# A change to a kernel

A Trainium2 kernel in raw Bass. Each change is traced through the code before it is run; then its result is given, and at the end why.

## The inputs

From the reference program:

~~~python
D_MODEL = 1024
BATCH = 1
SEQ = 512
DEPTH = 1
CHUNK = 64
N_PREV_CHUNKS = 8
BAND_CHUNKS = N_PREV_CHUNKS + 1
N_HEADS = 16
HEAD_DIM = 64
D_ATTN = N_HEADS * HEAD_DIM
D_CONV = D_MODEL
CONV_WIDTH = 3
MAX_REL = 256
D_FF = 4 * D_MODEL
N_BRANCHES = 2
EPS = 1e-6
NEG_INF = -1e30
Q_BLOCK = 128
SB_WIDTH = D_MODEL // 2
SB_HEAD_DIM = 64
SB_HEADS = SB_WIDTH // SB_HEAD_DIM
ML_WIDTH = D_MODEL - SB_WIDTH
ML_HEADS = 4
ML_HEAD_DIM = ML_WIDTH // ML_HEADS
MIX_WIDTH = SB_WIDTH + ML_WIDTH
CONV_WIDTH_2 = 4
IN_SIZES = (SB_WIDTH, SB_WIDTH, SB_WIDTH, 2 * ML_WIDTH, ML_WIDTH, ML_WIDTH, ML_HEADS, ML_HEADS)
IN_WIDTH = 3 * SB_WIDTH + 4 * ML_WIDTH + 2 * ML_HEADS
PEER_HEADS = 8
PEER_NKEYS = 128
PEER_EXPERTS = PEER_NKEYS * PEER_NKEYS
PEER_TOPK = 16
PEER_QDIM = 256
PEER_HALF = PEER_QDIM // 2
PEER_TOKEN_BLOCK = 128
N_MOD = 6
_drawn_inputs = setup_inputs
def setup_inputs(seed=0):
    out = dict(first_inputs(seed))
    for name, value in second_inputs(seed + 1).items():
        if name != "x":
            out[name + "_2"] = value
    return out
def setup_inputs(seed=0):
    import zlib
    import numpy as np
    out = dict(_drawn_inputs(seed))
    spreads = {}
    factors = {'q_norm_g': 7.044,
     'k_norm_g': 8.0,
     'conv_b': 3.798,
     'b_gate': 7.142,
     'g_norm1_2': 7.891,
     'b_igate_2': 64.0,
     'b_fgate_2': 3.47,
     'g_q_sb_2': 8.0,
     'g_k_sb_2': 8.0,
     'g_out_sb_2': 45.507,
     'g_out_ml_2': 29.055,
     'g_norm2_2': 12.988}
    for name, (base, spread) in spreads.items():
        noise = np.random.default_rng([zlib.crc32(name.encode()), seed]).standard_normal(out[name].shape)
        drawn = base * np.exp(spread * noise) if base else spread * noise
        out[name] = __import__('jax').numpy.asarray(drawn.astype(out[name].dtype))
    for name, factor in factors.items():
        out[name] = (out[name] * factor).astype(out[name].dtype)
    return out
~~~

## The kernel

This version passes the check below. Parts that the changes do not touch are left out, as marked.

~~~python
import itertools
from contextlib import ExitStack
import concourse.bass as bass
from concourse import mybir
F32 = mybir.dt.float32
U32 = mybir.dt.uint32
ACT = mybir.ActivationFunctionType
ALU = mybir.AluOpType
AX = mybir.AxisListType
S, D, P = 512, 1024, 128
T, HALVES, TT = 256, 2, 2
KT = D // P
# ... lines 13 to 17 left out
NML, HDML = 4, 128
SBW = NH2 * HD2
PH, NK, TOPK = 8, 128, 16
NSLOT = PH * TOPK
# ... lines 22 to 27 left out
LAX = {"skip_group_check": True}
# ... lines 29 to 58 left out
NO = {b: n for n, b in enumerate(SEQ)}
# ... lines 60 to 70 left out
    return [j for j in range(8 * len(FILL1)) if (KT * (j + 1) - 1) // PER_ITEM == i - 1]
LANE_BANK = (0, 1, 2, 3, 6, 7)
LANE, LANE_NO = [], []
_had = [0] * 6
for _n in range(NB):
    if evacuates(_n) and SEQ[_n][1] == V2:
        _lanes = (5, 4)
    elif evacuates(_n) and SEQ[_n][1] in (VM, OM) + FILL1:
        _lanes = (4, 5)
    elif evacuates(_n):
        _turn = sum(_had[:4]) % 4
        _lanes = (_turn, _turn + 1)
    elif SEQ[_n][1] == DN:
        _turn = sum(_had[:4]) % 4
        _lanes = (_turn, _turn + 1)
    else:
        _lanes = (0, 0)
    LANE.append(_lanes)
    LANE_NO.append(tuple(_had[l] for l in _lanes))
    if evacuates(_n):
        for _l in _lanes:
            _had[_l] += 1
# ... lines 93 to 106 stand in the diff
END_GROUP = [GROUP_OF[NSLOT * t + NSLOT - 1] for t in range(4)]
FINISH_AT = {END_GROUP[t] + 2: t for t in range(3)}
ENTRIES = []
for _g, (_s0, _s1) in enumerate(GROUPS):
    ENTRIES += range(_s0, _s1)
    if _g - 1 in END_GROUP:
        ENTRIES.append(-1 - END_GROUP.index(_g - 1))
ENTRIES.append(-4)
NUV0, NUV1, WIDE = 7, 17, 212
CHANGE = ENTRIES.index(WIDE)
BUF, TIMES, BEFORE = {}, {}, {}
_fills, _held = [0] * NUV1, [None] * NUV1
for _p, _e in enumerate(ENTRIES):
    _r = _p % NUV0 if _p < CHANGE else (_p - CHANGE + NUV0) % NUV1
    _fills[_r] += 1
    BUF[_e], TIMES[_e], BEFORE[_e] = _r, _fills[_r], _held[_r]
    _held[_r] = _e
NO_STEP = ((BG, 1), (BG, 3), (WO, 3), (DN, 11), (DN, 13), (DN, 14), (DN, 15), (WO2, 3))
MORE = (2, 6, 10, 14, 18)
TICKS = [int(hf == 1 and (kind, i) not in NO_STEP) for hf, kind, i in SEQ]
_ends = list(itertools.accumulate(1 + apart for apart in APART))
STEPS = _ends.index(sum(TICKS) + 4 + len(MORE)) + 1
assert GROUPS[STEPS][0] <= FIRST_PE and STEPS < GROUP_OF[15 * TOPK]
# ... lines 130 to 132 left out
ROUTED_AT = [[s1 // TOPK + 1] if s1 % TOPK == 0 and len(ROUTE_TICK) <= s1 // TOPK < 31 else [] for _, s1 in GROUPS]
# ... lines 134 to 136 left out
def late(g):
    return g + 1 < NG and APART[g + 1]
LISTS_OF = {g: [] for g in range(NG)}
_next = 0
for _g in range(STEPS, NG):
    if _next < 32 and GROUPS[_g][1] - GROUPS[STEPS][0] >= LIST_EVERY * _next:
# ... lines 143 to 145 left out
for _it in range(16):
    assert all(2 * _it + 1 not in LISTS_OF[_g] for _g in range(GROUP_OF[15 * TOPK + 16 * _it - 1] + 1, NG))
# ... lines 148 to 150 left out
def build(nc, a, out):
    ctx = ExitStack()
    with ctx:
        def sb(name, shape, dt=F32):
            return ctx.enter_context(nc.sbuf_tensor(name, shape, dt))
        def sem(name):
            return ctx.enter_context(nc.semaphore(name))
# ... lines 158 to 166 left out
        ones_1 = sb("ones_1", [P, T])
        strict = sb("strict", [P, P])
        after = sb("after", [P, 2 * P])
# ... lines 170 to 172 left out
        scr = sb("scr", [P, 4, T])
# ... lines 174 to 193 left out
        experts = sb("experts", [P, 2 * NSLOT], U32)
        gates = sb("gates", [P, 2 * NSLOT])
        h2_tok0 = sb("h2_tok0", [P, TT, D])
        gate2 = sb("gate2", [P, D])
        acc = sb("acc", [P, D])
        top0 = sb("top0", [P, 2, 512])
        onehot = sb("onehot", [P, 512])
# ... lines 201 to 209 left out
        cand = onehot[:, 0:256]
        PS = ctx.enter_context(nc.psum_tensor("PS", [P, 8, 512], F32))
        PSF = PS[:, :, :].rearrange("p b n -> p (b n)")
# ... lines 213 to 215 left out
        def flat(u, width):
            return reg[:, int(u * T):int(u * T) + width]
        def units(u, n):
            return flat(u, n * T).rearrange("p (n t) -> p n t", t=T)
        def rows_of(u, n, width):
            return flat(u, n * width).rearrange("p (n d) -> p n d", d=width)
        X = [units(0, 8), units(64, 8)]
        GA_ = [units(64, 8), units(0, 8)]
        H = units(8, 8)
        PROB = rows_of(72, 4, 512)
        REL = flat(72, 640)[0:NH1, :]
# ... lines 227 to 233 left out
        QS, KS, VS, VL = units(16, 4), units(20, 4), rows_of(24, TT, SBW), rows_of(28, TT, VROW)
        KM, QM = units(32 + E, 4), [units(68, 4), units(36 + E, 4)]
        KV0 = flat(40 + E, int((16 + E) * T))
# ... lines 237 to 242 left out
        def mixed(hf, m):
            return QS[:, m, :] if m < 4 else QM[hf][:, m - 4, :]
        def mixed_tok(hf, m, tt):
            return mixed(hf, m)[:, tt * P:(tt + 1) * P]
        def mixed_bank(hf, m):
            if m % 4 == 3:
                return out_tile(NO[hf, WO2, 1], m // 4)
            bank = 6 + m // 4 if m % 4 < 2 else 4 + m // 4
            return PS[:, bank, T * (m % 2):T * (m % 2) + T]
        QUERY = units(16, 8)
        SCORES = rows_of(24, 2 * PH * TT, NK)
        SUBT = rows_of(56, 16, NK)
        XSTAGE = [rows_of(72, TT, D), rows_of(48, TT, D)]
        H2 = [h2_tok0, rows_of(40, TT, D)]
        TOPV = [top0[:, 0, :], flat(72, 512)]
        TOPI = [top0[:, 1, :].bitcast(U32), flat(74, 512).bitcast(U32)]
        ada_sums = uv0[:, 0, :].rearrange("p (n c) -> p n c", c=BW)
        ada_cols = uv0[:, 1, 0:192]
        fold = uv0[:, 2, 0:32]
        ringf = ring[:, :, :, :].rearrange("p r k n -> p (r k n)")
        UV = [uv0[:, r, :] for r in range(NUV0)] + [ringf[:, r * 2 * D:(r + 1) * 2 * D] for r in range(NRING)]
        UV += [flat(u, 2 * D) for u in (0, 16, 56, 8, 64, 48)]
# ... lines 265 to 270 stand in the diff
        def bias_rows(h):
            return onehot[:, :] if h % 3 == 2 else toep[:, h % 3, :]
        def conv_tile(j):
            return spare[:, j % 4, :]
        def ncausal(hf):
            return 384 + 512 * hf
        def sb_bufs(hf):
            n = ncausal(hf)
            neg, z0, z1, a0, a1 = (flat(u, n) for u in SBB[hf])
            return neg, [z0, z1], [a0, a1, scr[:, :, :].rearrange("p a t -> p (a t)")[:, 0:n]]
        def causal(hf, kt):
            if kt == 2 * hf + 1:
                return slice(T * kt, T * kt + P), slice(P, T)
            return slice(T * kt, T * kt + T), slice(0, T)
        def causal_block(hf, kt, tt):
            at, qs = causal(hf, kt)
            return slice(at.start + tt * P - qs.start, at.start + tt * P - qs.start + P)
        def col(name, k=0):
            return par[:, COLS[name] + k:COLS[name] + k + 1]
        w_loaded = [sem(f"w_loaded{r}") for r in range(NRING)]
# ... lines 291 to 296 stand in the diff
        sq_done, ms_done, rt_done, rr_done, hb_done, hn_done = (sem(n) for n in (
            "sq_done", "ms_done", "rt_done", "rr_done", "hb_done", "hn_done"))
        halved, carried, conv_head, conv_a, conv_b = (sem(n) for n in ("halved", "carried", "conv_head", "conv_a", "conv_b"))
        toep_loaded = [sem(f"toep_loaded{b}") for b in range(3)]
        corner = sem("corner")
        rel_loaded, rel_turned, rel_stored, q_turned = (sem(n) for n in (
            "rel_loaded", "rel_turned", "rel_stored", "q_turned"))
        s_mm, s_max, s_exp, s_rinv, s_norm, p_xpose, p_copy, pv_mm, y_done = (sem(n) for n in (
            "s_mm", "s_max", "s_exp", "s_rinv", "s_norm", "p_xpose", "p_copy", "pv_mm", "y_done"))
        merge_a, merged_done, relu_sq = sem("merge_a"), sem("merged_done"), sem("relu_sq")
        silu_done, ada_acc, ada_turned, ada_folded, fold_built, ada_mm, mod_done, gain_done = (sem(n) for n in (
            "silu_done", "ada_acc", "ada_turned", "ada_folded", "fold_built", "ada_mm", "mod_done", "gain_done"))
        conv_first, conv2, tanh_qk, silu_qk, om_tanh, om_done, kv_stored, kv_loaded = (sem(n) for n in (
            "conv_first", "conv2", "tanh_qk", "silu_qk", "om_tanh", "om_done", "kv_stored", "kv_loaded"))
        gate_mm, gate_act, gate_row, b_xpose, b_copy, ones_col = (sem(n) for n in (
            "gate_mm", "gate_act", "gate_row", "b_xpose", "b_copy", "ones_col"))
        neg_done, z_mm, z_in, sb_ln, sb_sp, r_mm, sb_arg, sb_exp, y_mm, y2_copy = (sem(n) for n in (
            "neg_done", "z_mm", "z_in", "sb_ln", "sb_sp", "r_mm", "sb_arg", "sb_exp", "y_mm", "y2_copy"))
        ml_qk, ml_bc, ml_arg, ml_exp, ml_p, ml_mm, ml_abs, ml_max, ml_rec, ml_y, ml_sq = (sem(n) for n in (
            "ml_qk", "ml_bc", "ml_arg", "ml_exp", "ml_p", "ml_mm", "ml_abs", "ml_max", "ml_rec", "ml_y", "ml_sq"))
        y2_sum, y2_log, y2_root, y2_norm, y2_xpose, mix_sb = (sem(n) for n in (
            "y2_sum", "y2_log", "y2_root", "y2_norm", "y2_xpose", "mix_sb"))
        ml_log, ml_root, ml_norm, ml_xpose, mix_ml = (sem(n) for n in (
            "ml_log", "ml_root", "ml_norm", "ml_xpose", "mix_ml"))
        sub_loaded, sc_mm, sc_done, top_done, tok_xpose, tok_copy, x_stored = (sem(n) for n in (
            "sub_loaded", "sc_mm", "sc_done", "top_done", "tok_xpose", "tok_copy", "x_stored"))
        cand_done, best_done, gate_arg, gate_exp, gate_inv, gated, picked, routed = (sem(n) for n in (
            "cand_done", "best_done", "gate_arg", "gate_exp", "gate_inv", "gated", "picked", "routed"))
        dot_done, gelu_done, coef_done, diag_done, moe_mm, acc_done, fin_a, fin_b, stored = (sem(n) for n in (
            "dot_done", "gelu_done", "coef_done", "diag_done", "moe_mm", "acc_done", "fin_a", "fin_b", "stored"))
        stored_last = sem("stored_last")
        uv_in = [sem(f"uv_in{r}") for r in range(NUV1)]
# ... lines 329 to 344 left out
        def consumed(eng, e):
            if e < 0:
                eng.wait_ge(stored, 16 * -e)
            elif on_pe(e):
                eng.wait_ge(moe_mm, PE_NO[e] + 1)
            else:
                eng.wait_ge(acc_done, e + 1 - PE_NO[e])
        block = ctx.enter_context(nc.Block())
        @block.sync
        def _(sp):
# ... lines 355 to 384 left out
            for n in range(NB):
# ... lines 386 to 412 left out
                if (hf, kind, i) == (0, PQ, 0):
# ... lines 414 to 418 left out
                    sp.dma_start(kv_dram, flat(20, int((16 + E) * T))).then_inc(kv_stored, 16)
# ... lines 420 to 427 left out
            for half_row in range(2):
                cols = slice(512 * half_row, 512 * half_row + 512)
                sp.wait_ge(fin_b, 4 + half_row)
                sp.dma_start(out[0, 3 * P:4 * P, cols], UV[BUF[-4]][:, cols]).then_inc(stored_last, 16)
# ... lines 432 to 434 left out
        def _(gp):
# ... lines 436 to 441 left out
            gp.memset(ones_1[:, :], 1.0).then_inc(consts, 1)
# ... lines 443 to 467 left out
            for p, e in enumerate(ENTRIES):
# ... lines 469 to 493 left out
        def _(pe):
            def expert_steps():
                yield
                for g in range(1, NG + 1):
                    for s in range(*GROUPS[g - 1]):
                        if on_pe(s):
                            n = PE_NO[s]
                            begins = n == PE_NO[NSLOT * (s // NSLOT)]
                            if begins and s >= NSLOT:
                                pe.wait_ge(fin_a, 2 * (s // NSLOT) - 1)
                            pe.wait_ge(uv_in[BUF[s]], 16 * TIMES[s])
                            pe.wait_ge(diag_done, n + 1)
                            ends = n + 1 == PE_NO[NSLOT * (s // NSLOT + 1)]
                            for j in range(2):
                                mm = pe.matmul(PS[:, 6 + j, :], diag[:, n % 4, :], UV[BUF[s]][:, D + 512 * j:D + 512 * j + 512],
                                               start=begins, stop=ends, **LAX)
                            mm.then_inc(moe_mm, 1)
                    if g < NG and APART[g]:
# ... lines 512 to 514 left out
            def weights_block(n, moving, token_major=False, first=True, last=True, fresh=None, single=False, steps=True,
                              ready=None, order=range(KT)):
                pe.wait_ge(w_loaded[n % NRING], 16 * (n // NRING + 1))
                for t in range(2):
                    if first and LANE_NO[n][t]:
                        pe.wait_ge(evac[LANE[n][t]], LANE_NO[n][t])
                    for k in order:
# ... lines 522 to 527 left out
                        if token_major:
                            mm = pe.matmul(out_tile(n, t), mv[:, t * P:(t + 1) * P], w,
                                           start=first and k == order[0], stop=last and k == order[-1])
                        else:
                            mm = pe.matmul(out_tile(n, t), w[:, t * P:(t + 1) * P], mv,
# ... lines 533 to 535 left out
                    mm.then_inc(tile_done, 1)
# ... lines 537 to 549 left out
            def rms_sum(a_, k):
                pe.wait_ge(rms_sq, KT * a_ + k - 3)
                pe.matmul(PS[:, rms_bank(a_), 0:T], ones_d[:, :], scr[:, k % 4, :], start=k == 0, stop=k == KT - 1)\
                    .then_inc(rms_mm, 1)
            def rms_sums(a_):
# ... lines 555 to 557 left out
                pe.matmul(PS[:, rms_bank(a_), 0:T], ones_d[:, :], scr[:, 3, :], start=False, stop=True).then_inc(rms_mm, 1)
# ... lines 559 to 563 left out
            def head_means(hf, which, j):
# ... lines 565 to 568 left out
                for odd in range(2):
                    pe.matmul(PS[64 * odd:64 * odd + 64, 5, 0:T], half_sel[:, 6 - 2 * j:70 - 2 * j],
                              scr[:, 2 * (j % 2) + odd, :], start=j == 0, stop=j == 3, **LAX).then_inc(ms_done, 1)
            def head_spreads(hf, which, j):
# ... lines 573 to 576 left out
                for odd in range(2):
                    o = 64 * odd
                    pe.matmul(PS[:, spread_bank(odd), 0:T], spread[o:o + 64, 2 * j:2 * j + 2, :].rearrange("p a b -> p (a b)"),
                              hroot[o:o + 64, :], start=True, stop=True, **LAX).then_inc(hb_done, 1)
            def attention(hf):
# ... lines 582 to 587 left out
                def scores(*items):
# ... lines 589 to 591 left out
                    for own in range(1 - hf, 2):
                        for i in items:
# ... lines 594 to 596 left out
                            if own:
                                pe.matmul(PS[:, i % 3, T * hf:T * hf + w], q, k_[o:o + HD1, hd // 2, 0:w],
                                          start=hf == 0, stop=True, **LAX).then_inc(s_mm, 1)
                            else:
                                pe.matmul(PS[:, i % 3, 0:T], q, K[0][o:o + HD1, hd // 2, :], start=True, stop=True, **LAX)
                def transposes(i):
# ... lines 603 to 606 left out
                    for kt in range(qt + 1):
                        mm = pe.transpose(PS[:, 3 + i % 2, kt * P:(kt + 1) * P], PROB[:, i % 4, kt * P:(kt + 1) * P],
                                          ident[:, :])
                    mm.then_inc(p_xpose, 1)
                def values(pair):
# ... lines 612 to 615 left out
                    for kt in range(n_kt):
                        vv = V[0][:, kt, :] if hf and kt < 2 else v[:, kt - 2 * hf, :]
                        c0 = P if kt == 2 * hf + 1 else 0
                        for odd in range(2):
                            hd, o = 2 * pair + odd, HD1 * odd
                            mm = pe.matmul(PS[o:o + HD1, 5, c0:T], vv[:, hd * HD1:(hd + 1) * HD1], PROBT[odd][:, kt, c0:T],
                                           start=kt == 0, stop=kt == n_kt - 1, **LAX)
                            if kt == n_kt - 1:
                                mm.then_inc(pv_mm, 1)
# ... lines 625 to 644 left out
                    if i >= 6 and i % 4 == 2:
                        values(i // 4 - 1)
                    for _ in range(PER_ITEM // 2 if i else 0):
                        next(fill)
                assert next(fill, None) is None
                transposes(N_ITEMS - 1)
                values(NH1 // 2 - 1)
                pe.wait_ge(y_done, 8 * (hf + 1))
            def mixers(hf):
                _, _, ab = sb_bufs(hf)
                base, mb, nkt, R0 = NH2 * hf, NML * hf, 2 * hf + 2, 1024
                def logits(c):
                    o = HD2 * (c % 2)
                    if c:
                        pe.wait_ge(z_in, base + c)
                    if c >= 3 and c % 2:
                        pe.wait_ge(ml_p, mb + c // 2)
                    for kt in range(nkt):
                        at, qs = causal(hf, kt)
                        k_ = KS0[o:o + HD2, c // 2, kt * P:(kt + 1) * P] if hf and kt < 2 else \
                            KS[o:o + HD2, c // 2, (kt - 2 * hf) * P:(kt - 2 * hf + 1) * P]
                        mm = pe.matmul(PSF[:, at], k_, QS[o:o + HD2, c // 2, qs], start=kt % 2 == 0, stop=True, **LAX)
# ... lines 667 to 672 stand in the diff
                    for kt in range(nkt):
# ... lines 674 to 680 stand in the diff
                    mm.then_inc(r_mm, 1)
                def values(c):
                    pe.wait_ge(sb_exp, base + c + 1)
                    if c and c % 2 == 0:
                        pe.wait_ge(y2_copy, 4 * hf + c // 2)
                    if c == 0:
                        for i in range(2):
                            for t in range(2):
                                evac_wait(pe, NO[hf, V2, i], t)
                    for tt in range(TT):
                        c0 = P * tt + HD2 * (c % 2)
                        for kt in range(2 * hf + tt + 1):
                            vv = VS0[:, kt, :] if hf and kt < 2 else VS[:, kt - 2 * hf, :]
                            mm = pe.matmul(PS[:, 4, c0:c0 + HD2], ab[c % 3][:, causal_block(hf, kt, tt)],
                                           vv[:, c * HD2:(c + 1) * HD2], start=kt == 0, stop=kt == 2 * hf + tt, **LAX)
                    mm.then_inc(y_mm, 1)
                def gate_row_spread(e):
                    if e:
                        evac_wait(pe, NO[hf, *fill_block(2 * e - 1)], 1)
                    else:
                        pe.wait_ge(gate_row, 8 * hf + 8)
                        evac_wait(pe, NO[hf, V2, 1], 0)
                    sel = ident[0:NML, e:e + 1].broadcast_to([NML, P])
                    pe.matmul(PS[:, 7, 0:T], sel, row_c, start=True, stop=True).then_inc(ml_bc, 1)
                def ml_scores(e):
# ... lines 706 to 711 left out
                    for kt in range(nkt):
# ... lines 713 to 715 left out
                        mm = pe.matmul(PSF[:, at], k_, QM[hf][:, e, qs], start=kt % 2 == 0, stop=True, **LAX)
                    mm.then_inc(ml_qk, 1)
                def ml_values(e):
# ... lines 719 to 725 left out
                    for tt in range(TT):
                        for kt in range(2 * hf + tt + 1):
                            vv = VL0[:, kt, :] if hf and kt < 2 else VL[:, kt - 2 * hf, :]
                            mm = pe.matmul(PS[:, 5, T * tt:T * tt + HDML + 1], wts[:, causal_block(hf, kt, tt)],
                                           vv[:, e * (HDML + 1):(e + 1) * (HDML + 1)],
                                           start=tt == 0 and kt == 0, stop=kt == 2 * hf + tt, **LAX)
                    mm.then_inc(ml_mm, 1)
# ... lines 733 to 758 left out
                for row, c0 in ((row_b, 0), (row_f, TT * NML)):
                    for kt in range(TT):
                        mm = pe.transpose(PS[:, 5, c0 + kt * NML:c0 + (kt + 1) * NML], row[:, kt * P:(kt + 1) * P],
                                          ident[0:NML, 0:NML])
                mm.then_inc(b_xpose, 1)
                for c in range(NH2):
# ... lines 765 to 772 left out
                    else:
                        pe.wait_ge(ml_arg, 8 * hf + nkt * (c // 2 + 1))
# ... lines 775 to 783 left out
            def turn_mixed(hf, m):
# ... lines 785 to 794 left out
                for tt in range(TT):
                    mm = pe.transpose(mixed_bank(hf, m)[:, tt * P:(tt + 1) * P], mixed_tok(hf, m, tt), ident[:, :])
                mm.then_inc(y2_xpose if m < 4 else ml_xpose, 1)
            def half(hf):
# ... lines 799 to 804 left out
                for which, kind in ((0, K1), (1, V1)):
                    for i in range(4):
                        for t in weights_block(NO[hf, kind, i], h, token_major=kind == V1):
# ... lines 808 to 810 left out
                            elif kind == K1 and t == 0:
# ... lines 812 to 824 left out
                def modulation(g):
# ... lines 826 to 828 left out
                    for q in range(4):
                        pe.matmul(PS[32 * q:32 * q + 32, 5, c0:c1], fold[:, :], ada_cols[:, 4 * c0 + q:4 * c1:4],
                                  start=True, stop=True, **LAX).then_inc(ada_mm, 1)
# ... lines 832 to 859 left out
                for k in range(KT):
                    for g in range(2):
                        mm = pe.matmul(PS[32 * g:32 * g + NML, 7, 0:T], w_if[:, k, g * NML:(g + 1) * NML], H[:, k, :],
                                       start=k == 0, stop=k == KT - 1, **LAX)
                        if k == KT - 1:
                            mm.then_inc(gate_mm, 1)
# ... lines 866 to 888 left out
                def side_scores(m):
# ... lines 890 to 892 left out
                    for tt in range(TT):
                        mm = pe.matmul(PS[:, 4 + m % 2, tt * P:(tt + 1) * P], QUERY[:, m % 8, tt * P:(tt + 1) * P],
                                       SUBT[:, m, :], start=True, stop=True, **LAX)
                    mm.then_inc(sc_mm, 1)
# ... lines 897 to 913 left out
                for g in range(8):
# ... lines 915 to 917 left out
                    for j in range(4):
                        mm = pe.transpose(PS[:, 4 + g % 2, j * P:(j + 1) * P],
                                          src[:, 4 * part + j, tt * P:(tt + 1) * P], ident[:, :])
                    mm.then_inc(tok_xpose, 1)
                if hf == 0:
                    for g in range(2):
                        pe.wait_ge(tok_copy, 7 + g)
                        for j in range(4):
                            k = 40 + 4 * g + j
                            mm = pe.matmul(PS[:, 4 + g, j * P:(j + 1) * P], mod[:, k:k + 1].broadcast_to([P, P]),
                                           ident[:, :], start=True, stop=True, **LAX)
                        mm.then_inc(tok_xpose, 1)
            pe.wait_ge(consts, 1)
            for k in range(4):
                pe.wait_ge(rms_sq, k + 1)
                pe.matmul(PS[:, 4, 0:T], ones_d[:, :], scr[:, k, :], start=k == 0, stop=False).then_inc(rms_mm, 1)
# ... lines 934 to 941 left out
        def _(act):
            soft_ready = [False]
            def expert_steps():
                for g in range(NG + 1):
                    if g:
                        for s in range(*GROUPS[g - 1]):
                            if on_pe(s):
                                n = PE_NO[s]
                                act.wait_ge(coef_done, g)
                                if n >= 4:
                                    act.wait_ge(moe_mm, n - 3)
                                act.activation(diag[:, n % 4, :], ident[:, :], ACT.Copy, scale=coef[:, s % 16:s % 16 + 1])\
                                    .then_inc(diag_done, 1)
                    if g < NG and APART[g]:
# ... lines 956 to 958 left out
                    if g < NG:
                        s0, s1 = GROUPS[g]
# ... lines 961 to 992 left out
            def rms_square(a_, src, k):
# ... lines 994 to 998 left out
                act.activation(scr[:, k % 4, :], src[:, k, :], ACT.Square).then_inc(rms_sq, 1)
# ... lines 1000 to 1029 left out
            def head_squares(hf, kind, m0, raw, root=None):
                for i in range(COUNT[kind]):
                    n = NO[hf, kind, i]
                    for t in range(2):
# ... lines 1034 to 1037 left out
                        act.activation(scr[:, m % 4, :], out_tile(n, t), ACT.Square).then_inc(sq_done, 1)
# ... lines 1039 to 1070 left out
            def attention(hf):
# ... lines 1072 to 1101 left out
                def fill_steps(tiles):
                    for j in tiles:
                        if j % 2:
                            tick(hf, FILL1[j // 8], j % 8 // 2)
                        elif hf and j in MORE:
# ... lines 1107 to 1122 left out
            def half(hf):
# ... lines 1124 to 1189 left out
                act.activation(row_a, row_a, ACT.Ln, bias=ones_1[0:NML, 0:1]).then_inc(gate_act, 1)
# ... lines 1191 to 1207 left out
                _, zb, ab = sb_bufs(hf)
                base, mb, nkt = NH2 * hf, NML * hf, 2 * hf + 2
                ready_for_soft()
                def soft(c):
                    a_ = ab[c % 3]
# ... lines 1213 to 1215 left out
                    act.activation(a_, zb[c % 2], ACT.Abs).then_inc(sb_ln, 1)
# ... lines 1217 to 1219 left out
                    act.activation(a_, a_, ACT.Ln, bias=ones_1[:, 0:1]).then_inc(sb_ln, 1)
# ... lines 1221 to 1225 left out
                def ml_exps(e):
                    act.wait_ge(ml_arg, 8 * hf + nkt * (e + 1))
# ... lines 1228 to 1238 left out
                def ml_scale(e):
# ... lines 1240 to 1243 left out
                    for tt in range(TT):
# ... lines 1245 to 1247 left out
                        act.activation((scr, spare)[tt][:, 3, P:T], mixed_tok(hf, 4 + e, tt), ACT.Square,
# ... lines 1249 to 1281 left out
                for c in range(NH2):
                    act.wait_ge(sb_arg, base + c + 1)
                    act.activation(ab[c % 3], zb[c % 2], ACT.Exp).then_inc(sb_exp, 1)
# ... lines 1285 to 1308 left out
                    elif hf:
# ... lines 1310 to 1377 left out
            for k in range(4):
                act.activation(scr[:, k, :], X[0][:, k, :], ACT.Square).then_inc(rms_sq, 1)
# ... lines 1380 to 1388 left out
        def _(dve):
# ... lines 1390 to 1402 left out
            def routing(item):
# ... lines 1404 to 1410 left out
                dve.tensor_tensor(cand.rearrange("p (i j) -> p i j", j=TOPK), side_v[0].unsqueeze(2).broadcast_to(square),
                                  side_v[1].unsqueeze(1).broadcast_to(square), ALU.add).then_inc(cand_done, 1)
# ... lines 1413 to 1427 left out
                oh = onehot[:, :].rearrange("p (s k) -> p s k", k=16)
                oh4 = onehot[:, :].rearrange("p (s k i) -> p s k i", k=TOPK, i=16)
# ... lines 1430 to 1435 left out
                dve.tensor_reduce(picks[:, :, :].rearrange("p s k -> p (s k)"), oh, AX.X, ALU.add).then_inc(picked, 1)
                dve.wait_ge(picked, 5 * item + 5)
                dve.scalar_tensor_tensor(experts[:, 16 * it:16 * it + 16], picks[:, 0, :], float(NK), picks[:, 1, :],
                                         ALU.mult, ALU.add).then_inc(routed, 1)
# ... lines 1440 to 1446 left out
            def dot_products(g):
                s0, s1 = GROUPS[g]
                if s0 >= 16:
                    dve.wait_ge(gelu_done, GROUP_OF[s1 - 17] + 1)
                for s in range(s0, s1):
                    u = UV[BUF[s]][:, 0:D]
                    dve.wait_ge(uv_in[BUF[s]], 16 * TIMES[s])
                    dve.tensor_tensor_reduce(out=u, in0=u, in1=H2[s // 256][:, s // NSLOT % 2, :], scale=1.0, scalar=0.0,
                                             op0=ALU.mult, op1=ALU.add, accum_out=dots[:, s % 16:s % 16 + 1])\
                        .then_inc(dot_done, 1)
            def coefficients(g):
                s0, s1 = GROUPS[g]
                dve.wait_ge(gelu_done, g + 1)
                dve.wait_ge(gated, s0 // TOPK + 1)
                if s0 >= 16:
                    dve.wait_ge(diag_done, PE_NO[s1 - 16])
                    dve.wait_ge(acc_done, s1 - 16 - PE_NO[s1 - 16])
                q, w = s0 % 16, s1 - s0
                dve.tensor_tensor(coef[:, q:q + w], acts[:, q:q + w], gates[:, s0 % 256:s0 % 256 + w], ALU.mult)\
                    .then_inc(coef_done, 1)
            def accumulate(g):
                dve.wait_ge(coef_done, g + 1)
                for s in range(*GROUPS[g]):
# ... lines 1470 to 1477 stand in the diff
                            dve.tensor_scalar(acc[:, :], v, c, None, ALU.mult).then_inc(acc_done, 1)
                        else:
                            dve.wait_ge(acc_done, n)
                            dve.scalar_tensor_tensor(acc[:, :], v, c, acc[:, :], ALU.mult, ALU.add).then_inc(acc_done, 1)
            def finish(t):
                s1 = NSLOT * (t + 1)
                x = UV[BUF[-1 - t]][:, 0:D]
                dve.wait_ge(moe_mm, PE_NO[s1])
                dve.wait_ge(acc_done, s1 - PE_NO[s1])
                shared = PE_NO[s1] > PE_NO[s1 - NSLOT]
                if shared:
                    dve.tensor_tensor(acc[:, :], PS[:, 6:8, :].rearrange("p b n -> p (b n)"), acc[:, :], ALU.add)\
                        .then_inc(fin_a, 1)
                    dve.wait_ge(fin_a, 2 * t + 1)
                dve.tensor_tensor(acc[:, :], acc[:, :], gate2[:, :], ALU.mult).then_inc(fin_a, 1 if shared else 2)
# ... lines 1493 to 1510 stand in the diff
                for g in range(NG + 1):
                    if g in FINISH_AT:
# ... lines 1513 to 1521 stand in the diff
                    if g < NG and APART[g]:
                        for item in ROUTED_AT[g - 1]:
                            routed_item = item
# ... lines 1525 to 1531 stand in the diff
                            for item in ROUTED_AT[g]:
                                routed_item = item
                                routing(item)
                    yield
                finish_last()
            experts_dve = expert_steps()
            ticked = []
            def tick(hf, kind, i):
                n = NO[hf, kind, i]
                ticked.append(n)
                for _ in range(TICKS[n]):
                    next(experts_dve)
            def only_ticks(hf, *kinds):
                for kind in kinds:
                    for i in range(COUNT[kind]):
                        tick(hf, kind, i)
            def rms_add(a_, k):
                dve.wait_ge(rms_sq, KT * a_ + k - 3)
                if k > 1:
                    dve.wait_ge(rms_added, rms_added_by(a_) + k - 1)
                dve.tensor_tensor(rstd[:, :], scr[:, 0, :] if k == 1 else rstd[:, :], scr[:, k % 4, :], ALU.add)\
# ... lines 1553 to 1567 left out
            def attention(hf):
                base = 2 * NH1 * hf
                def biased(i):
# ... lines 1571 to 1576 left out
                    dve.tensor_tensor_reduce(out=PROB[:, i % 4, 0:w], in0=PS[:, i % 3, 0:w],
                                             in1=bias_rows(hd)[:, w - 1::-1], scale=1.0, scalar=-NEG,
                                             op0=ALU.add, op1=ALU.min, accum_out=negmax[:, i % 4:i % 4 + 1])\
# ... lines 1580 to 1588 left out
                def fill_tile(j):
                    kind, i, t = FILL1[j // 8], j % 8 // 2, j % 2
                    n = NO[hf, kind, i]
                    if kind == CP:
                        tile_wait(dve, n, t)
                        evac_wait(dve, NO[hf, GC, i], t)
                        dve.scalar_tensor_tensor(GCM[:, j % 8, :], GCM[:, j % 8, :], 1.0, out_tile(n, t),
                                                 ALU.add, ALU.mult).then_inc(evac_sem(n, t), 1)
# ... lines 1597 to 1599 left out
                for i in range(N_ITEMS + 1):
# ... lines 1601 to 1608 left out
                    for j in filled(i):
                        if j % 2:
                            tick(hf, FILL1[j // 8], j % 8 // 2)
                        elif hf and j in MORE:
                            next(experts_dve)
                y_copy(7)
            def half(hf):
# ... lines 1616 to 1619 left out
                def modulation(kind):
                    for _, i in zip(range(N_ADA[kind]), ada):
# ... lines 1622 to 1624 left out
                        for k in range(1, KT):
                            dve.wait_ge(ada_acc, KT * i + k)
                            dve.scalar_tensor_tensor(ac, ring[:, n % NRING, k, :], silu_c[:, k:k + 1], ac, ALU.mult, ALU.add)\
# ... lines 1628 to 1631 left out
                        dve.tensor_reduce(ada_cols[:, 8 * i:8 * i + 8], turned.rearrange("p (b c) -> p b c", c=32), AX.X, ALU.add)\
                            .then_inc(ada_folded, 1)
                def mod_part(g):
                    c0, c1 = ((0, 2 * ADA_EARLY), (2 * ADA_EARLY, 48))[g]
                    dve.wait_ge(ada_mm, 4 * g + 4)
                    dve.tensor_tensor(mod[:, c0:c1], PS[:, 5, c0:c1], par[:, COLS["b_ada"] + c0:COLS["b_ada"] + c1], ALU.add)\
# ... lines 1638 to 1640 left out
                    dve.scalar_tensor_tensor(gs[:, g, :], mod[:, 24 * g + 8:24 * g + 16], 1.0, par[:, gain:gain + 8],
                                             ALU.add, ALU.mult).then_inc(gain_done, 1)
# ... lines 1643 to 1686 left out
                for i in range(4):
                    n = NO[hf, BG, i]
                    for t in range(2):
# ... lines 1690 to 1693 left out
                        dve.scalar_tensor_tensor(c, UC[:, j, 1:T + 1], col("conv_w", 8 + j), c, ALU.mult, ALU.add)\
                            .then_inc(conv_a, 1)
                        dve.wait_ge(conv_a, at + 1)
                        dve.scalar_tensor_tensor(c, UC[:, j, 0:T], col("conv_w", j), c, ALU.mult, ALU.add).then_inc(conv_b, 1)
# ... lines 1698 to 1702 left out
                for i in range(4):
                    n = NO[hf, AP_, i]
                    for t in range(2):
# ... lines 1706 to 1709 left out
                        dve.scalar_tensor_tensor(tmp[:, j % 2, :], GA_[hf][:, j, :], 1.0, out_tile(n, t), ALU.add, ALU.mult)\
                            .then_inc(evac_sem(n, t), 1)
                        evac_wait(dve, n, t)
                        dve.tensor_tensor(GCM[:, j, :], GCM[:, j, :], tmp[:, j % 2, :], ALU.add).then_inc(merged_done, 1)
                    tick(hf, AP_, i)
                    modulation(AP_)
                for i in range(4):
                    n = NO[hf, WO, i]
                    for t in range(2):
                        tile_wait(dve, n, t)
                        dve.scalar_tensor_tensor(x[:, 2 * i + t, :], out_tile(n, t), 0.5, x[:, 2 * i + t, :],
                                                 ALU.mult, ALU.add).then_inc(evac_sem(n, t), 1)
# ... lines 1722 to 1728 left out
                def residual(i):
                    n = NO[hf, DN, i]
                    for t in range(2):
                        k = 2 * (i // 4) + t
                        tile_wait(dve, n, t)
                        dve.tensor_tensor(x[:, k, :], out_tile(n, t), x[:, k, :], ALU.add).then_inc(evac_sem(n, t), 1)
# ... lines 1735 to 1756 left out
                def conv(j):
# ... lines 1758 to 1761 left out
                    for back in (1, 2, 3):
                        if back > 1:
                            dve.wait_ge(conv2, at + back - 1)
                        dve.scalar_tensor_tensor(c, QKR[:, j, 3 - back:T + 3 - back], col("conv_w_2", 8 * (3 - back) + j), c,
                                                 ALU.mult, ALU.add).then_inc(conv2, 1)
                def silu(j):
                    dve.wait_ge(tanh_qk, 8 * hf + j + 1)
                    dst = (QM[hf] if j < 4 else KM)[:, j % 4, :]
                    dve.scalar_tensor_tensor(dst, dst, 1.0, conv_tile(j), ALU.add, ALU.mult).then_inc(silu_qk, 1)
                dve.memset(VL.rearrange("p t (e x) -> p t e x", x=HDML + 1)[:, :, :, HDML], 1.0).then_inc(ones_col, 1)
                only_ticks(hf, Q2, K2)
                for g, row in enumerate((row_b, row_f)):
                    dve.wait_ge(gate_mm, 2 * hf + g + 1)
                    dve.tensor_scalar(row, PS[32 * g:32 * g + NML, 7, 0:T],
                                      par[32 * g:32 * g + NML, COLS["b_i"] + g:COLS["b_i"] + g + 1], None, ALU.add).then_inc(gate_row, 1)
                at = 8 * hf
                def gate_rows(part):
                    if part == 0:
# ... lines 1780 to 1783 left out
                        dve.tensor_tensor_scan(row_a, ones_1[0:NML, :], row_f, carry[:, 0:1] if hf else 0.0,
                                               ALU.mult, ALU.add).then_inc(gate_row, 1)
# ... lines 1786 to 1791 left out
                    if part == 2:
                        dve.wait_ge(gate_row, at + 6)
                        dve.tensor_tensor(row_f, row_a, row_c, ALU.add).then_inc(gate_row, 1)
# ... lines 1795 to 1801 left out
                neg, zb, ab = sb_bufs(hf)
                base, mb, ncol, nkt = NH2 * hf, NML * hf, ncausal(hf), 2 * hf + 2
# ... lines 1804 to 1810 left out
                    head_scale(hf, 2, m // 2, m % 2, (QS if m < 4 else KS)[:, m % 4, :], col("q_g_2" if m < 4 else "k_g_2"))
                for j in range(8):
                    conv(j)
                    if j:
                        silu(j - 1)
                    if j >= 4:
                        qk_scale(2 * (j - 4))
                        qk_scale(2 * (j - 4) + 1)
                    else:
                        gate_rows(j)
                    if j == 3:
                        masks()
                    if j % 2:
                        tick(hf, QKM, j // 2)
                silu(7)
                if hf == 0:
                    dve.tensor_copy(qcarry[:, :, :], QKR[:, :, T:T + 3]).then_inc(carried, 1)
                dve.wait_ge(neg_done, 3 * hf + 3)
                def logits_in(c):
                    dve.wait_ge(z_mm, base + c + 1)
                    if c >= 2:
                        dve.wait_ge(sb_exp, base + c - 1)
# ... lines 1833 to 1839 stand in the diff
                        dve.wait_ge(ml_mm, mb + e)
                    else:
                        dve.wait_ge(b_copy, 2 * hf + 1)
                    for kt in range(nkt):
                        at_, qs = causal(hf, kt)
                        mask = neg[:, at_] if kt < 2 * hf else after[:, 0:at_.stop - at_.start]
                        dve.scalar_tensor_tensor(wts[:, at_], PS[:, 7, qs], b_cols[:, kt, e:e + 1], mask,
                                                 ALU.add, ALU.add).then_inc(ml_arg, 1)
                def ml_product(e):
                    dve.wait_ge(ml_exp, mb + e + 1)
                    dve.wait_ge(ml_qk, mb + e + 1)
                    dve.scalar_tensor_tensor(wts[:, 0:ncol], PSF[:, 0:ncol], 0.25 * HDML ** -0.5, wts[:, 0:ncol],
                                             ALU.mult, ALU.mult).then_inc(ml_p, 1)
                def ml_inverse(e):
                    dve.wait_ge(ml_abs, mb + e + 1)
                    dve.wait_ge(b_copy, 2 * (hf + 1))
                    dve.tensor_tensor(den[:, e, :], den[:, e, :], em_cols[:, :, e], ALU.max).then_inc(ml_max, 1)
                    dve.wait_ge(ml_max, mb + e + 1)
                    dve.reciprocal(den[:, e, :], den[:, e, :]).then_inc(ml_rec, 1)
                def pair_sums(pair):
                    dve.wait_ge(y2_copy, 4 * hf + pair + 1)
                    dve.tensor_reduce(mean_sb[:, 4 * pair:4 * pair + 4], half_square[pair % 2][:, :].rearrange("p (n d) -> p n d", d=HD2),
                                      AX.X, ALU.add).then_inc(y2_sum, 1)
# ... lines 1863 to 1872 left out
                def sigmoid(i):
                    dve.wait_ge(om_tanh, 4 * hf + i + 1)
                    dve.tensor_scalar(OMT[:, i, :], OMT[:, i, :], 0.5, 0.5, ALU.mult, ALU.add).then_inc(om_done, 1)
# ... lines 1876 to 1885 left out
                for c in range(NH2):
                    z = zb[c % 2]
                    dve.wait_ge(r_mm, base + c + 1)
                    dve.tensor_tensor(z, z, PSF[:, 1024:1024 + ncol], ALU.subtract).then_inc(sb_arg, 1)
# ... lines 1890 to 1922 left out
                for i in range(4):
                    n = NO[hf, WO2, i]
                    for t in range(2):
                        j = 2 * i + t
                        tile_wait(dve, n, t)
                        dve.scalar_tensor_tensor(x[:, j, :], out_tile(n, t), mod[:, 16 + j:17 + j], x[:, j, :],
                                                 ALU.mult, ALU.add).then_inc(evac_sem(n, t), 1)
# ... lines 1930 to 1959 left out
            for k in (5, 6, 7):
                dve.wait_ge(own_sq, k - 3 if k == 5 else k - 1)
                dve.tensor_tensor(H[:, 4, :], H[:, 4, :], H[:, k, :], ALU.add).then_inc(own_sq, 1)
# ... lines 1963 to 2018 left out
~~~

## The check

Each version is built for the chip and then run in the instruction-level simulator with its race detector on. The run must end, and the outputs must be finite and agree with the reference within bounds. A version can fail by a data race, a semaphore race, a deadlock, NaN or inf, wrong values, a read of memory that it has not written, or a refusal by the build. The simulator fills memory that was never written with NaN and refuses most reads of bytes that still belong to an earlier tile.

## Change 1, to the kernel above

~~~diff
--- before.py
+++ after.py
@@ -93,14 +93,13 @@
 NS = 4 * NSLOT
 FOUR = ((152, 188),)
 IN_FOURS = set(itertools.chain(*(range(a, b) for a, b in FOUR)))
-GROUPS = [(s, s + (4 if s in IN_FOURS else 2)) for s in range(0, 2 * NSLOT, 2) if s not in IN_FOURS or s % 4 == 0] + [(s, s + 4) for s in range(2 * NSLOT, NS - 4, 4)] \
-    + [(NS - 4, NS - 2), (NS - 2, NS - 1), (NS - 1, NS)]
+GROUPS = [(s, s + (4 if s in IN_FOURS else 2)) for s in range(0, 2 * NSLOT, 2) if s not in IN_FOURS or s % 4 == 0] + [(s, s + 4) for s in range(2 * NSLOT, NS, 4)]
 NG = len(GROUPS)
 APART = [s0 - 1 in IN_FOURS for s0, _ in GROUPS]
 GROUP_OF = [g for g, (s0, s1) in enumerate(GROUPS) for _ in range(s0, s1)]
 FIRST_PE = 206
 def on_pe(s):
-    return FIRST_PE <= s < NS - 2 and s % 2 == 0
+    return FIRST_PE <= s <= NS - 4 and s % 2 == 0 or s in (NS - 7, NS - 5)
 PE_NO = [0]
 for _s in range(NS):
     PE_NO.append(PE_NO[-1] + on_pe(_s))
@@ -265,6 +264,7 @@
         tmp = spare[:, 0:2, :]
         diag = spare[:, 2:4, :].rearrange("p a (b c) -> p (a b) c", c=P)
         PROBT = [scr, spare]
+        later, later_right = flat(7, T), scr[:, 3, P:T]
         row_b, row_f, row_a, row_c = (toep[0:NML, j // 2, T * (j % 2):T * (j % 2) + T] for j in range(4))
         def u_tile(hf, m):
             return UL[:, m, :] if m < 24 else UH[hf][:, m - 24, :]
@@ -291,6 +291,7 @@
         tile_done = sem("tile_done")
         evac = [sem(f"evac{t}") for t in range(6)]
         x_loaded, par_loaded, w_if_loaded, consts = (sem(n) for n in ("x_loaded", "par_loaded", "w_if_loaded", "consts"))
+        later_sum = sem("later_sum")
         x_first, own_sq = sem("x_first"), sem("own_sq")
         rms_sq, rms_added, rms_mm, rms_ln, rms_rec, h_pre, h_done = (sem(n) for n in (
             "rms_sq", "rms_added", "rms_mm", "rms_ln", "rms_rec", "h_pre", "h_done"))
@@ -667,6 +668,8 @@
                     mm.then_inc(z_mm, 1)
                 def sums(c):
                     a_ = ab[c % 3]
+                    if hf:
+                        pe.wait_ge(later_sum, 3 * (c + 1))
                     pe.wait_ge(sb_sp, base + c + 1)
                     if c:
                         pe.wait_ge(sb_arg, base + c)
@@ -674,7 +677,14 @@
                         at, qs = causal(hf, kt)
                         mm = pe.matmul(PSF[:, R0 + at.start:R0 + at.stop], tri[:, :], a_[:, at],
                                        start=kt % 2 == 0, stop=True, **LAX)
-                        for k2 in range(kt + 1, nkt):
+                        if hf and kt == 0:
+                            mm = pe.matmul(PSF[:, R0:R0 + T], ones_1[:, 0:P], later, start=False, stop=True, **LAX)
+                        elif hf and kt == 1:
+                            pe.matmul(PSF[:, R0 + T:R0 + T + P], ones_1[:, 0:P], a_[:, 2 * T:2 * T + P],
+                                      start=False, stop=True, **LAX)
+                            mm = pe.matmul(PSF[:, R0 + T + P:R0 + 2 * T], ones_1[:, 0:P], later_right,
+                                           start=False, stop=True, **LAX)
+                        for k2 in range(kt + 1, nkt if not hf or kt == 2 else kt + 1):
                             at2, qs2 = causal(hf, k2)
                             mm = pe.matmul(PSF[:, R0 + at.start + qs2.start - qs.start:R0 + at.stop], ones_1[:, 0:P],
                                            a_[:, at2], start=False, stop=True, **LAX)
@@ -1470,8 +1480,6 @@
                     if not on_pe(s):
                         n = s - PE_NO[s]
                         v, c = UV[BUF[s]][:, D:2 * D], coef[:, s % 16:s % 16 + 1]
-                        if s == NS - 2:
-                            dve.wait_ge(fin_a, 7)
                         if s // NSLOT and n == (s // NSLOT) * NSLOT - PE_NO[s // NSLOT * NSLOT]:
                             dve.wait_ge(fin_b, s // NSLOT)
                         if n == (s // NSLOT) * NSLOT - PE_NO[s // NSLOT * NSLOT]:
@@ -1493,18 +1501,18 @@
                 dve.wait_ge(fin_a, 2 * t + 2)
                 dve.wait_ge(uv_in[BUF[-1 - t]], 16 * TIMES[-1 - t])
                 dve.tensor_tensor(x, x, acc[:, :], ALU.add).then_inc(fin_b, 1)
-            def merge_last():
-                dve.wait_ge(moe_mm, PE_NO[NS])
-                dve.wait_ge(acc_done, NS - 2 - PE_NO[NS - 2])
-                dve.tensor_tensor(acc[:, :], PS[:, 6:8, :].rearrange("p b n -> p (b n)"), acc[:, :], ALU.add).then_inc(fin_a, 1)
             def finish_last():
                 x = UV[BUF[-4]][:, 0:D]
+                dve.wait_ge(moe_mm, PE_NO[NS])
                 dve.wait_ge(acc_done, NS - PE_NO[NS])
+                halves = [slice(0, 512), slice(512, 1024)]
+                for half_row, cols in enumerate(halves):
+                    dve.tensor_tensor(acc[:, cols], PS[:, 6 + half_row, :], acc[:, cols], ALU.add).then_inc(fin_a, 1)
                 dve.wait_ge(uv_in[BUF[-4]], 16 * TIMES[-4])
-                for half_row in range(2):
-                    cols = slice(512 * half_row, 512 * half_row + 512)
+                for half_row, cols in enumerate(halves):
+                    dve.wait_ge(fin_a, 7 if half_row == 0 else 8)
                     dve.tensor_tensor(acc[:, cols], acc[:, cols], gate2[:, cols], ALU.mult).then_inc(fin_a, 1)
-                    dve.wait_ge(fin_a, 8 + half_row)
+                    dve.wait_ge(fin_a, 9 + half_row)
                     dve.tensor_tensor(x[:, cols], x[:, cols], acc[:, cols], ALU.add).then_inc(fin_b, 1)
             def expert_steps():
                 routed_item = 0
@@ -1513,9 +1521,9 @@
                         finish(FINISH_AT[g])
                     if g:
                         coefficients(g - 1)
+                        if g == NG - 1:
+                            dot_products(g)
                         accumulate(g - 1)
-                        if g < NG and GROUPS[g][0] == NS - 2:
-                            merge_last()
                     if routed_item:
                         gate_weights(routed_item)
                         routed_item = 0
@@ -1525,7 +1533,8 @@
                             routing(item)
                         yield
                     if g < NG:
-                        dot_products(g)
+                        if g < NG - 1:
+                            dot_products(g)
                         for j in LISTS_OF[g]:
                             top_list(1, j, 32 + j)
                         if not late(g):
@@ -1833,7 +1842,17 @@
                     dve.scalar_tensor_tensor(zb[c % 2], PSF[:, 0:ncol], HD2 ** -0.5, neg, ALU.mult, ALU.add).then_inc(z_in, 1)
                 def softplus(c):
                     dve.wait_ge(sb_ln, 3 * (base + c) + 3)
-                    dve.scalar_tensor_tensor(ab[c % 3], zb[c % 2], 0.0, ab[c % 3], ALU.max, ALU.add).then_inc(sb_sp, 1)
+                    a_ = ab[c % 3]
+                    dve.scalar_tensor_tensor(a_, zb[c % 2], 0.0, a_, ALU.max, ALU.add).then_inc(sb_sp, 1)
+                    if hf:
+                        if c:
+                            dve.wait_ge(r_mm, base + c)
+                        dve.wait_ge(sb_sp, base + c + 1)
+                        dve.tensor_tensor(later, a_[:, T:2 * T], a_[:, 2 * T:3 * T], ALU.add).then_inc(later_sum, 1)
+                        dve.tensor_tensor(later_right, a_[:, 2 * T + P:3 * T], a_[:, 3 * T:3 * T + P], ALU.add)\
+                            .then_inc(later_sum, 1)
+                        dve.wait_ge(later_sum, 3 * c + 1)
+                        dve.tensor_tensor(later[:, P:T], later[:, P:T], a_[:, 3 * T:3 * T + P], ALU.add).then_inc(later_sum, 1)
                 def ml_weights(e):
                     dve.wait_ge(ml_bc, mb + e + 1)
                     if e:
~~~

### Trace

1. Hunks in order.
   - GROUPS: slots 508 to 511 become one group of four, so NG drops by 2. `on_pe` gains 505 and 507; 504, 506 and 508 stay on PE.
   - New names `later` (unit 7 of `reg`) and `later_right` (`scr[:, 3, P:T]`).
   - New semaphore `later_sum`.
   - PE `sums`: a new wait, and for hf=1 fewer ones-matmuls into `PSF` from column 1024.
   - `accumulate`: the fin_a 7 wait goes. `merge_last` is folded into `finish_last`, which merges by halves.
   - Expert steps: the last `dot_products` moves ahead of `accumulate(NG-2)`.
   - `softplus`: three adds for hf=1.

2. Group tables. Group NG-2 is 504..507, all on PE. Group NG-1 is 508 on PE and 509, 510, 511 on DVE. END_GROUP[3] becomes NG-1 and FINISH_AT uses only t<3. The ENTRIES order does not change: the three markers for t=0..2 stay inside and -4 stays last. ROUTED_AT for s1=512 gives 32, which fails `< 31`, as before. The groups below 508 are unchanged, so the STEPS assertion keeps its numbers.

3. PE accumulation. `ends = n + 1 == PE_NO[NSLOT * (s // NSLOT + 1)]`: for s=508, PE_NO[509] equals PE_NO[512], so stop falls on 508. Four consecutive PE slots use four diag slots. ACT waits `moe_mm, n - 3` before reusing one, which closes the reuse. Row 3 begins with a wait on fin_a 5, given by `finish(2)`.

4. Could the moved dot products wait on a buffer that is never released? At g=NG-1 they read 508..511. With 17 buffers the previous holders are 491..494, whose groups were accumulated before this iteration (accumulation has reached 503). The gelu wait is GROUP_OF[495]+1, already reachable. ACT needs `coef_done` of group NG-2 for the diags, and `coefficients(g - 1)` is issued first. There is no cycle. The guard `g < NG - 1` prevents a second call.

5. `finish_last` counts. Three finishes give fin_a 6. The merges bring 7 and 8. Half 0 waits 7, multiplies (9), waits 9 and adds (fin_b 4). Half 1 waits 8, multiplies (10), waits 10 and adds (fin_b 5). SP waits for 4 and 5. All increments are from DVE, whose queue is strict FIFO. The merge waits for every moe_mm and every acc_done, so banks 6 and 7 are idle. Each merge has one PSUM input, which is legal. Removing the fin_a 7 wait is consistent, since acc is no longer merged before slot 510.

6. Arithmetic for hf=1. The blocks lie at columns 0, 256, 512 and 768 (128 wide, right queries only). The old R0 block is tri·a0 plus ones·(a1+a2), with a3 on the right. `later` is a[256:512]+a[512:768], with a[768:896] added on its right half. That agrees. Old block 1 is a2 plus a3 on the right; the left uses a[512:640] and the right uses a[640:768]+a[768:896]. That agrees. Block 2 keeps k2=3 and block 3 has none. Start flags clear each bank first at kt 0 and 2, so the added matmuls accumulate. The last `mm` is the tri matmul of kt=3, and it carries r_mm.

7. Counts of `later_sum`. The three adds of c end at 3c+3, and PE waits 3(c+1). The third add waits 3c+1, so its in-place read of `later` follows the first. The adds wait `sb_sp, base + c + 1` for a_. Reuse waits `r_mm, base + c`, meaning sums(c-1) has ended. `sums(c-1)` asks only for softplus(c-1) and the earlier subtraction, so the printed waits form no cycle.

8. Does unit 7 hold anything? X[0] and GA_[1] cover units 0..7. GA_[1] was last read at AP_ of half 1, before the mixers. The wide expert buffer at unit 0 begins at entry 212. The SBB offsets are left out, so overlap with a z or a buffer cannot be decided. Widths of 896 are 3.5 units, and two of them from unit 0 would end exactly at 7.

9. Does `scr[:, 3, P:T]` hold anything? The third a buffer is scr flat 0:896, ending at scr[:, 3, 0:128], so columns 128..255 of row 3 lie outside it. However, ACT's `ml_scale(e)` prints `act.activation((scr, spare)[tt][:, 3, P:T], mixed_tok(hf, 4 + e, tt), ACT.Square,`. With tt=0 this writes precisely the bytes of `later_right`, for e=0..3, in both halves. The change leaves that line alone.

10. Can that write fall inside the life of `later_right`? The life runs from the second add in softplus(c) to r_mm of sums(c). PE pairs e with c//2 (`ml_arg, 8 * hf + nkt * (c // 2 + 1)`), so ml_scale work is spread among the heads. A place after exp(c), which waits `sb_arg, base + c + 1` and so follows r_mm, and before soft(c+1), whose sb_ln gates softplus(c+1), would be safe. Between soft(c+1) and exp(c+1) ACT has no wait on later_sum or r_mm, and DVE and PE touch the bytes then. That slot, while sums and the subtraction are awaited, is where ACT has time for mLSTM work. Two z buffers also suggest that soft runs ahead of exp. The call order in ACT's loop is left out.

11. Neighbours. `tri` and `ones_1` operands are fp32 in SBUF over all 128 partitions, and the DVE adds are SBUF to SBUF from partition 0. Both are legal. The `spare` half of ml_scale's scratch is not touched by the new names.

12. Weighing. The expert tail, the counts and the sums hold. The riskiest new access is `later_right`, which shares its bytes with ACT's squares. No printed line orders ml_scale against the add or against the PE read; only left-out lines, a particular call order or a wait, would. The forecast is an unordered ACT write against the DVE write or PE read of `scr[:, 3, P:T]`, met in the mixers of half 1.

Verdict before the run: it fails with a data race (chance of passing: 40 in 100).

### Result

The version failed with a data race.

~~~text
RaceCondition: Single-core race (core 0)
WRITE(scr) without proper synchronization with prior op READ(scr) which is PE instruction #3826, but this WRITE is only synchronized with PE instructions through #3821.
Prior Instruction I-7677 :  PE Matmult out=[dt.float32@PS_set+1408:[[4096, 128], [1, 128]]] in=[dt.float32@scr_set+896:[[1024, 128], [1, 128]], dt.float32@ones_1_set:[[256, 128], [1, 128]]] start_tensor_calc=False stop_tensor_calc=True tile_size=(128, 128) tile_position=(0, 0) 
Current Instruction I-11008 : ACT Activation wait:S[ml_sq]>=7 out=[dt.float32@scr_set+896:[[1024, 128], [1, 128]], dt.float32@ml_cols_set+16:[[24, 128], [1, 1]]] in=[dt.float32@reg_set+9224:[[20736, 128], [1, 128]], 0, 1, 0] func=ActivationFunctionType.Square  update:S[ml_sq]++1
~~~

## Trying a fix

Steps 9 and 10 found this. PE #3826 reads `later_right` at `scr` 896; ACT's tt=0 Square, known to PE only through #3821, overwrites it. Its output is likely throwaway. Using `spare` for both squares, ordered by `ml_sq`, frees the bytes and keeps the reduced sums.

~~~diff
--- before.py
+++ after.py
@@ -1256,5 +1256,6 @@
                         if mb + e:
                             act.wait_ge(ml_sq, 2 * (mb + e - 1) + tt + 1)
-                        act.activation((scr, spare)[tt][:, 3, P:T], mixed_tok(hf, 4 + e, tt), ACT.Square,
+                        act.wait_ge(ml_sq, 2 * (mb + e) + tt)
+                        act.activation(spare[:, 3, P:T], mixed_tok(hf, 4 + e, tt), ACT.Square,
                                        accum_out=mean_ml[:, e, tt:tt + 1]).then_inc(ml_sq, 1)
                     act.wait_ge(ml_sq, 2 * (mb + e + 1))
~~~

The Square no longer writes the bytes of `later_right`, so the reported pair is gone. Each square waits for its predecessor; the failing e=0, tt=0 square of half 1 now waits for 8 instead of 7, which fits two increments per head. Left-out uses of `ml_sq` or of `spare` row 3 could break that. The home of `later` in unit 7 and the changed expert tail also remain untested, but their printed counts hold. Chance of passing: 76 in 100.

The patched version passed the check.

The run confirms that the reported pair is gone and that the added wait is reachable; it was not run on a chip. "known to PE only through #3821" has the direction reversed: ACT's write is ordered after PE's instructions only through #3821. The patch cures the fault but gives up the alternation of two scratches. That the output is throwaway and how `ml_sq` counts rested on left-out lines. A separate tensor for `later_right`, space permitting, would also mend it.

## Why change 1 failed

The rule comes from the Trainium skill's architecture overview: engines run independently, and unsynchronised access to the same memory is a real hazard. These bytes were already ACT's scratch. In the version before, `sums` read nothing from them, since the third `a` buffer ends just below, so the Square needed no order against it. On a chip the Square could overwrite the sums before PE reads them (not run).

The trace in hindsight. The forecast was right. Step 9 decided it, by matching `later_right` with the tt=0 output of `ml_scale`. Step 10 could not see ACT's call order, which is left out; the message settles it as unordered against the PE read. Whether the DVE add also raced with the Square in the failing version stays open; in the patched version the Square no longer writes those bytes.

Step 8 is false in "The wide expert buffer at unit 0 begins at entry 212": slot 212 takes r=7. With 17 buffers, 7 of them `uv0` and 6 in `reg`, the ring has 4, so unit 0 is r=11 and its first entry is slot 216. Step 8's doubt about overlap with the `SBB` buffers rested on left-out offsets. The patched version keeps `later` in unit 7 and passed, so the check met no fault there.

To carry over. When a change parks a value in a seemingly spare slice of a shared scratch tensor, list every engine's reads and writes of those exact columns, throwaway outputs of accumulating activations included, and find what orders each against the new writes and reads.
